# A change to a kernel

A Trainium2 kernel in raw Bass. Each change is traced through the code before it is run; then its result is given, and at the end why.

## The inputs

From the reference program:

~~~python
D_MODEL = 2048
BATCH = 1
SEQ = 256
DEPTH = 1
MIX_WIDTH = D_MODEL
DIFF_WIDTH = MIX_WIDTH // 2
SB_WIDTH = MIX_WIDTH - DIFF_WIDTH
DIFF_HEADS = 4
DIFF_QK_DIM = DIFF_WIDTH // (2 * DIFF_HEADS)
DIFF_V_DIM = 2 * DIFF_QK_DIM
SB_HEADS = 8
SB_HEAD_DIM = SB_WIDTH // SB_HEADS
D_FF = ((8 * D_MODEL // 3 + 255) // 256) * 256
ROPE_THETA = 500000.0
ROPE_DIM = DIFF_QK_DIM // 4
Q_BLOCK = 128
EPS = 1e-5
DIFF_QK_COLS = DIFF_HEADS * DIFF_QK_DIM
DIFF_V_COLS = DIFF_HEADS * DIFF_V_DIM
IN_COLS = 4 * DIFF_QK_COLS + DIFF_V_COLS + 3 * SB_WIDTH
kernel_name = "hybrid_diffattn_stickbreaking_macaron"
_drawn_inputs = setup_inputs
def setup_inputs(seed: int = 0) -> dict:
    key = jax.random.key(seed)
    ks = jax.random.split(key, 24)
    f32 = jnp.float32
    nrm = lambda k, shape, s: jax.random.normal(k, shape, f32) * s
    gain = lambda k, n: 1.0 + 0.01 * jax.random.normal(k, (DEPTH, n), f32)
    return {
        "x": jax.random.normal(ks[0], (BATCH, SEQ, D_MODEL), f32),
        "ffn1_norm": gain(ks[1], D_MODEL),
        "ffn1_w_gate": nrm(ks[2], (DEPTH, D_MODEL, D_FF), D_MODEL ** -0.5),
        "ffn1_w_up": nrm(ks[3], (DEPTH, D_MODEL, D_FF), D_MODEL ** -0.5),
        "ffn1_w_down": nrm(ks[4], (DEPTH, D_FF, D_MODEL), D_FF ** -0.5),
        "mix_norm": gain(ks[5], D_MODEL),
        "w_in": nrm(ks[6], (DEPTH, D_MODEL, IN_COLS), D_MODEL ** -0.5),
        "q_norm": gain(ks[7], DIFF_QK_DIM),
        "k_norm": gain(ks[8], DIFF_QK_DIM),
        "lambda_q1": nrm(ks[9], (DEPTH, DIFF_QK_DIM), 0.1),
        "lambda_k1": nrm(ks[10], (DEPTH, DIFF_QK_DIM), 0.1),
        "lambda_q2": nrm(ks[11], (DEPTH, DIFF_QK_DIM), 0.1),
        "lambda_k2": nrm(ks[12], (DEPTH, DIFF_QK_DIM), 0.1),
        "subln": gain(ks[13], DIFF_V_DIM),
        "w_out": nrm(ks[14], (DEPTH, MIX_WIDTH, D_MODEL), MIX_WIDTH ** -0.5),
        "ffn2_norm": gain(ks[15], D_MODEL),
        "ffn2_w_gate": nrm(ks[16], (DEPTH, D_MODEL, D_FF), D_MODEL ** -0.5),
        "ffn2_w_up": nrm(ks[17], (DEPTH, D_MODEL, D_FF), D_MODEL ** -0.5),
        "ffn2_w_down": nrm(ks[18], (DEPTH, D_FF, D_MODEL), D_FF ** -0.5),
        "final_norm": gain(ks[19], D_MODEL),
    }
def setup_inputs(seed=0):
    import zlib
    import numpy as np
    out = dict(_drawn_inputs(seed))
    spreads = {}
    factors = {'ffn1_norm': 8.0,
     'mix_norm': 5.838,
     'q_norm': 23.653,
     'k_norm': 23.969,
     'lambda_q1': 3.513,
     'subln': 64.0,
     'ffn2_norm': 44.51,
     'final_norm': 33.894,
     'lambda_q2': 6.841,
     'lambda_k2': 3.734}
    for name, (base, spread) in spreads.items():
        noise = np.random.default_rng([zlib.crc32(name.encode()), seed]).standard_normal(out[name].shape)
        drawn = base * np.exp(spread * noise) if base else spread * noise
        out[name] = __import__('jax').numpy.asarray(drawn.astype(out[name].dtype))
    for name, factor in factors.items():
        out[name] = (out[name] * factor).astype(out[name].dtype)
    return out
~~~

## The kernel

This version passes the check below. Parts that the changes do not touch are left out, as marked.

~~~python
from contextlib import ExitStack
import concourse.bass as bass
from concourse import mybir
F32 = mybir.dt.float32
F32R = mybir.dt.float32r
ALU = mybir.AluOpType
ACT = mybir.ActivationFunctionType
AX_X = mybir.AxisListType.X
P = 128
STRIP = 256
EPS = 1e-5
LAMBDA_INIT = 0.2
NEG = -1e30
# ... lines 14 to 20 left out
NORM_MIX, NORM_FFN2, NORM_FINAL = 1, 2, 3
def columns(table):
    at, out = 0, {}
# ... lines 24 to 27 left out
def hybrid_layer(nc, x_t, params, consts, ffn1_gate, ffn1_up, ffn1_down, w_in, w_out,
# ... lines 29 to 31 left out
    T = x_t.shape[2]
    KB = D // P
    NS = D // STRIP
# ... lines 35 to 37 left out
    phases = []
    s = g = r = 0
    ff_parts = []
    at = 0
# ... lines 42 to 61 left out
    for n, ph in enumerate(phases):
# ... lines 63 to 72 left out
    sb = lambda kind, p: (("sb_v", 4 + p, sb0 + 2 * (SBW // STRIP) + p) if kind == "v" else
                          ("sb_qk", 2 * p + (kind == "k"), sb0 + (kind == "k") * (SBW // STRIP) + p))
# ... lines 75 to 99 stand in the diff
        def sem(name):
            return ctx.enter_context(nc.semaphore(name))
        x_res = sbuf("x_res", [NS, 2, T])
        x_split = sbuf("x_split", [NS, 2, 2, T], F32R)
        h_split = sbuf("h_split", [NS, 2, 2, T], F32R)
# ... lines 105 to 107 left out
        strip_sum = sbuf("strip_sum", [2, 2, T])
        squares = sbuf("squares", [2, 2, T])
# ... lines 110 to 116 stand in the diff
        param_at, param_n = columns(PARAM_COLS)
        const_sb = sbuf("const_sb", [const_n])
        param_sb = sbuf("param_sb", [param_n])
# ... lines 120 to 127 stand in the diff
        lam_diff = sbuf("lam_diff", [1])
        neg_lam = sbuf("neg_lam", [1])
        warm = sbuf("warm", [2])
        qk = sbuf("qk", [4, 2, T])
        v = sbuf("v", [2, 2, STRIP])
# ... lines 133 to 147 stand in the diff
        first_squares = [qk[:, st, :, :] for st in range(4)] + [head_out[:, h, :, :] for h in range(2)] + \
                        [squares[:, h, :, :] for h in range(2)]
        psum = ctx.enter_context(nc.psum_tensor("psum", [P, 8, 512], F32))
# ... lines 151 to 167 left out
        psum_freed = sem("psum_freed")
# ... lines 169 to 180 left out
        norm_mean = sem("norm_mean")
        norm_power = sem("norm_power")
        norm_diag = sem("norm_diag")
        norm_spread_done = sem("norm_spread_done")
        norm_ready = sem("norm_ready")
        prepared = sem("prepared")
# ... lines 187 to 193 left out
        lam_exped = sem("lam_exped")
# ... lines 195 to 209 stand in the diff
        max_step = sem("max_step")
        exped = sem("exped")
        weight_step = sem("weight_step")
        first_map_scaled = sem("first_map_scaled")
# ... lines 214 to 227 stand in the diff
        sb_abs = sem("sb_abs")
        sb_z = sem("sb_z")
# ... lines 230 to 244 left out
        used_value = lambda c: USED_CREDIT + c + 1
# ... lines 246 to 256 stand in the diff
            a, b = int(first), n - int(last)
# ... lines 258 to 268 left out
        def both(ap):
            return ap.unsqueeze(1).broadcast_to([ap.shape[0], 2, ap.shape[1]])
# ... lines 271 to 314 left out
        def _(pool):
# ... lines 316 to 326 left out
            def power(out, in_, done):
                nc.gpsimd.tensor_tensor(out, in_, const("minus_half").broadcast_to(out.shape), ALU.pow).then_inc(done, 1)
            def norm_rstd(n):
                pool.wait_ge(norm_mean, n + 1)
# ... lines 331 to 365 stand in the diff
            norm_rstd(NORM_FINAL)
            pool.wait_ge(x_hi_made, 8 * NORM_FINAL + NS)
            pool.wait_ge(norm_ready, NORM_FINAL + 1)
# ... lines 369 to 372 left out
        def _(act):
# ... lines 374 to 489 left out
            def sb_hi_parts(p):
                act.wait_ge(sb_values_done, p + 1)
                nc.scalar.activation(h_split[:, 4 + p, :, 0, :], psum[:, 4:6, 0:256], ACT.Copy).then_inc(sb_hi, 1)
# ... lines 493 to 501 stand in the diff
                        nc.scalar.activation(lam_exp[:, :], psum[:, 4, 0:2], ACT.Exp).then_inc(lam_exped, 1)
# ... lines 503 to 512 left out
                def scale_first_map(p):
                    act.wait_ge(exped, 2 * p + 2)
                    act.wait_ge(weight_step, 3 * p + 1)
                    for h in range(2):
                        for b, (lo, hi) in enumerate(((0, 128), (128, 384))):
                            ins = nc.scalar.activation(prob[:, h, lo:hi], prob[:, h, lo:hi], ACT.Copy,
                                                       scale=inv_sum[:, h, b:b + 1])
                    ins.then_inc(first_map_scaled, 1)
# ... lines 521 to 535 stand in the diff
                    act.wait_ge(sb_scores_done, p + 1)
                    got = psum[:, 4:6, 0:384]
                    nc.scalar.activation(softplus, got, ACT.Abs, scale=SCALE).then_inc(sb_abs, 1)
                    nc.scalar.activation(z, got, ACT.Copy, scale=SCALE).then_inc(sb_z, 1)
                    act.wait_ge(sb_abs, p + 1)
                    nc.scalar.activation(softplus, softplus, ACT.Exp, scale=-1.0).then_inc(sb_log, 1)
# ... lines 542 to 546 left out
                for cc, kind, n in pe_steps:
                    if kind == "scores":
                        after[cc + 2].append((exps_1, n))
                        after[cc + 3].append((exps_2, n))
# ... lines 551 to 560 stand in the diff
                        after[cc].append((sb_exp, n))
                    if kind == "sb_values" and cc < 48:
                        after[cc].append((sb_hi_parts, n))
                for m, (kind, n, _) in enumerate(mix_strips):
                    s = ph["s0"] + m
                    for half in range(2):
                        cc = 2 * m + half
                        if half:
                            if kind in ("diff_qk", "sb_qk"):
                                copy_lo(s, m % 2, 1.0)
                            else:
                                act.wait_ge(chunk_used, used_value(2 * s + 1))
                                act.wait_ge(psum_freed, freed_value(s - 1))
                                act.wait_ge(norm_power, NORM_MIX + 1)
                                for b in range(2):
                                    ins = nc.scalar.activation(lo_sum[:, m % 2, b, :], psum[:, 2 * (m % 2) + b, 256:512],
                                                               ACT.Copy, scale=rstd_tok[:, b:b + 1])
# ... lines 578 to 587 stand in the diff
# ... lines 588 to 592 left out
        def _(dve):
# ... lines 594 to 625 left out
            def norm_means(n):
                dve.wait_ge(norm_done, n + 1)
                nc.vector.tensor_scalar(mean_sq[:, 0:2], psum[:, 4:6, 0], 1.0 / D, EPS, ALU.mult, ALU.add).then_inc(norm_mean, 1)
                if n != NORM_FINAL:
                    clear_sum()
            def norm_diagonal(n):
# ... lines 632 to 641 stand in the diff
                dve.wait_ge(norm_ready, n + 1)
            dve.wait_ge(params_landed, 16)
            lam = param("lambda").rearrange("p (a b) -> p a b", b=2)
            nc.vector.tensor_tensor(lam_in[:, :], lam[:, :, 0], lam[:, :, 1], ALU.mult).then_inc(lam_ready, 1)
            nc.vector.tensor_scalar(subln_gain[:, :], param("subln"), 1.0 - LAMBDA_INIT, None, ALU.mult)
            for st in range(NS):
# ... lines 648 to 653 left out
                cols = slice(2 * q * STRIP, 2 * (q + 1) * STRIP)
                nc.vector.tensor_tensor(w_split[:, c, 1, cols], w_raw[:, c, cols], w_split[:, c, 0, cols].bitcast(F32),
                                        ALU.subtract).then_inc(lo_made if q % 2 else even_lo, 1)
# ... lines 657 to 666 stand in the diff
                dve.wait_ge(lam_ready, 2)
                nc.vector.tensor_scalar(neg_lam[:, :], lam_diff[:, :], -LAMBDA_INIT, None, ALU.add).then_inc(lam_ready, 1)
# ... lines 669 to 740 left out
            def sb_lo_parts(p):
                dve.wait_ge(sb_hi, p + 1)
                nc.vector.tensor_tensor(h_split[:, 4 + p, :, 1, :], psum[:, 4:6, 0:256],
# ... lines 744 to 771 stand in the diff
                    stt(prob[:, :, :], psum[:, 4:8, 0:384], SCALE, mask, ALU.mult, ALU.add).then_inc(scored, 1)
                def maxima(p):
                    dve.wait_ge(scored, p + 1)
# ... lines 775 to 790 left out
                def weights(p):
                    dve.wait_ge(weight_step, 3 * p + 2)
                    dve.wait_ge(first_map_scaled, p + 1)
                    for h in range(2):
                        for b, (lo, hi) in enumerate(((0, 128), (128, 384))):
                            ins = stt(prob[:, h, lo:hi], prob[:, 2 + h, lo:hi], inv_sum[:, 2 + h, b:b + 1],
# ... lines 797 to 819 stand in the diff
# ... lines 820 to 828 left out
                def sb_exponent(p):
                    dve.wait_ge(sb_sums_done, p + 1)
                    nc.vector.tensor_tensor(sb_weight, z, psum[:, 6:8, 0:384], ALU.subtract).then_inc(sb_expo, 1)
                    dve.wait_ge(sb_expo, 2 * p + 1)
# ... lines 833 to 854 stand in the diff
                        after[cc].append((sb_exponent, n))
                    if kind == "sb_values" and cc < 48:
                        after[cc].append((sb_lo_parts, n))
                for cc, kind, n in pe_steps:
                    if kind == "scores":
                        after[cc].append((masked, n))
# ... lines 861 to 869 stand in the diff
                    for half in range(2):
                        cc = 2 * m + half
# ... lines 872 to 879 stand in the diff
                                    out = v[:, b, n % 2, :] if kind == "diff_v" else v[:, b, 0, :]
# ... lines 881 to 884 left out
                                ins.then_inc(psum_freed, 1)
# ... lines 886 to 901 stand in the diff
            dve.wait_ge(x_hi_made, 8 * NORM_FINAL + NS)
            for lo, hi in DVE_OUT:
                nc.vector.tensor_tensor(x_blocks[:, lo:hi, :], x_blocks[:, lo:hi, :],
                                        rstd[:, :].unsqueeze(1).broadcast_to([P, hi - lo, T]), ALU.mult).then_inc(out_ready, 1)
        @block.tensor
        def _(pe):
# ... lines 908 to 961 left out
            def x_strips(n, second):
                return lambda k: (x_ready, 8 * n + (HALF_K * second + k) // 2 + 1) if k % 2 == 0 else None
            def wait_banks(kind, n):
                for e in sorted(before[(kind, n)]):
                    pe.wait_ge(*bank_freed[e[0]](e[1]))
            def norm(n):
# ... lines 968 to 976 left out
                if n == NORM_FINAL:
                    for b in range(2):
                        pe.wait_ge(last_squared, b + 1)
# ... lines 980 to 996 stand in the diff
                    s = ph["s0"] + 2 * i
                    pe.wait_ge(psum_freed, s + 1)
# ... lines 999 to 1011 left out
            def residual(ph):
# ... lines 1013 to 1019 left out
                def body(i):
                    for j in range(2):
# ... lines 1022 to 1037 left out
                            merged_chunk(2 * s + 1, 2 * j + 1, j, kn, True, h_block(1), last_ready, last_block)
# ... lines 1039 to 1051 stand in the diff
                for c in range(4):
# ... lines 1053 to 1064 left out
            def weighted_values(out, v0, v1, weights):
                mm(out, v0, weights[:, 0:T], start=True, stop=False)
                return mm(out[:, P:T], v1, weights[:, T:384], start=False, stop=True)
            def values(p):
                pe.wait_ge(turn_copied, p + 1)
                pe.wait_ge(v_ready, 2 * p + 2)
# ... lines 1071 to 1089 stand in the diff
                for h in range(2):
                    q, k = qk[:, 0, h, :], qk[:, 1, h, :]
                    mm(psum[:, 4 + h, 0:T], k[:, 0:P], q, start=True, stop=True)
# ... lines 1093 to 1110 left out
            def lambda_sums(_):
                pe.wait_ge(lam_ready, 1)
# ... lines 1113 to 1121 stand in the diff
                    for half in range(2):
                        if half == 0:
# ... lines 1124 to 1130 stand in the diff
            for ph in phases:
# ... lines 1132 to 1137 stand in the diff
    import numpy as np
    key, tok = np.arange(P), np.arange(256)
    c = {"ones": np.ones((P, P)), "ident": np.eye(P), "tri": key[:, None] >= key[None, :]}
    diag = np.where(key[:, None] >= key[None, :], 0.0, NEG)
    c["causal"] = np.concatenate([diag, np.zeros((P, P)), diag], axis=1)
    after = key[None, :] > key[:, None]
# ... lines 1144 to 1157 left out
    blocks = width // P
    x_t = np.ascontiguousarray(np.asarray(x)[0].T.reshape(blocks, P, tokens).transpose(1, 0, 2))
    column = lambda a: np.asarray(a).reshape(-1, P).T
    swapped = lambda a: np.concatenate([np.asarray(a)[..., 16:32], np.asarray(a)[..., 0:16], np.asarray(a)[..., 32:]], axis=-1)
# ... lines 1162 to 1173 left out
    got = r.results[0]["out_t"]
    return np.ascontiguousarray(got.transpose(1, 0, 2).reshape(width, tokens).T)[None]
~~~

## The check

Each version is built for the chip and then run in the instruction-level simulator with its race detector on. The run must end, and the outputs must be finite and agree with the reference within bounds. A version can fail by a data race, a semaphore race, a deadlock, NaN or inf, wrong values, a read of memory that it has not written, or a refusal by the build. The simulator fills memory that was never written with NaN and refuses most reads of bytes that still belong to an earlier tile. The race detector takes semaphore waits and drains, with what follows from them, as order. Queue order serves between TensorE's matmuls and transposes, except in the row-tile case below; on another engine it does not order a compute instruction's write after an earlier compute instruction's read, whatever the distance. It also counts as data races, when nothing orders them, two engines on one PSUM bank and 32-partition quadrant, reads included; two matmuls from different row tiles of one tiling mode into one bank and quadrant; and two Pool instructions in which different Q7 cores both read or both write the same 16 partitions, the cores being counted from each operand's start partition. A wait on an engine's compute instruction covers its earlier compute instructions. Most reads of SBUF or PSUM bytes last written under another tensor's name are refused, padding included.

## Change 1, to the kernel above

~~~diff
--- before.py
+++ after.py
@@ -75,25 +75,28 @@
     for kind, p in (("q", 0), ("k", 0), ("v", 0), ("q", 1), ("k", 1), ("v", 1),
                     ("q", 2), ("k", 2), ("q", 3), ("k", 3), ("v", 2), ("v", 3)):
         mix_strips.append(sb(kind, p))
-    pe_steps = [(1, "norm", NORM_MIX), (2, "norm_spread", NORM_MIX), (3, "qk_norm", 0), (4, "qk_spread", 0)]
-    for n, m in enumerate((1, 2, 3, 6, 7, 8, 9), start=1):
-        pe_steps += [(2 * m + 2, "qk_norm", n), (2 * m + 3, "qk_spread", n)]
+    pe_steps = [(1, "norm", NORM_MIX), (2, "norm_spread", NORM_MIX)]
+    qk_strip = (0, 1, 2, 3, 6, 7, 8, 9)
+    for n, m in enumerate(qk_strip):
+        pe_steps.append((2 * m + 3, "qk_turn", n))
     pe_steps.append((11, "lambda", 0))
     for p in range(2):
         pe_steps += [(12 * p + 10, "scores", p), (12 * p + 15, "turn", p), (12 * p + 16, "values", p),
-                     (12 * p + 17, "out_norm", p), (12 * p + 18, "out_spread", p)]
+                     (12 * p + 18, "out_turn", p)]
     for p, (a, b, c) in enumerate(((29, 31, 33), (34, 36, 38), (40, 42, 46), (44, 46, 48))):
         pe_steps += [(a, "sb_scores", p), (b, "sb_sums", p), (c, "sb_values", p)]
-    rank = {"values": 0, "sb_values": 0, "qk_spread": 0, "out_spread": 0}
+    rank = {"values": 0, "sb_values": 0, "qk_turn": 0, "out_turn": 0}
     pe_steps.sort(key=lambda e: (e[0], rank.get(e[1], 1)))
-    banks = {"lambda": "X", "norm": "X", "norm_spread": "Y", "qk_norm": "X", "qk_spread": "Y", "scores": "XY",
-             "turn": "X", "values": "Y", "out_norm": "X", "out_spread": "Y", "sb_scores": "X", "sb_sums": "Y", "sb_values": "X"}
+    bank_sets = {"lambda": "4", "norm": "45", "norm_spread": "6", "scores": "4567", "turn": "45", "values": "67",
+                 "out_turn": "45", "sb_scores": "45", "sb_sums": "67", "sb_values": "45"}
+    qk_bank = lambda n: 6 if n % 2 == 0 else 4
+    banks_of = lambda step: str(qk_bank(step[1])) if step[0] == "qk_turn" else bank_sets[step[0]]
     order = [("norm", 0), ("norm_spread", 0)] + [e[1:] for e in pe_steps]
     order += [(kind, n) for n in (NORM_FFN2, NORM_FINAL) for kind in ("norm", "norm_spread")]
     before = {}
     for n, step in enumerate(order):
-        before[step] = {next(e for e in reversed(order[:n]) if b in banks[e[0]])
-                        for b in banks[step[0]] if any(b in banks[e[0]] for e in order[:n])}
+        before[step] = {next(e for e in reversed(order[:n]) if b in banks_of(e))
+                        for b in banks_of(step) if any(b in banks_of(e) for e in order[:n])}
     with ExitStack() as ctx:
         def sbuf(name, shape, dt=F32):
             return ctx.enter_context(nc.sbuf_tensor(name, [P, *shape], dt))
@@ -110,7 +113,7 @@
         silu_out = sbuf("silu_out", [2, T])
         square_sum = sbuf("square_sum", [2, T])
         mean_sq = sbuf("mean_sq", [4])
-        diag = sbuf("diag", [4, P])
+        diag = sbuf("diag", [2, P])
         rstd = sbuf("rstd", [T])
         rstd_tok = sbuf("rstd_tok", [2])
         const_at, const_n = columns(CONST_COLS)
@@ -120,8 +123,10 @@
         const = lambda name: const_sb[:, const_at[name][0]:const_at[name][1]]
         param = lambda name: param_sb[:, param_at[name][0]:param_at[name][1]]
         gain = param("gain").rearrange("p (n k) -> p n k", n=4)
-        cos_gain = sbuf("cos_gain", [2, T])
-        sin_gain = sbuf("sin_gain", [2, T])
+        rope_gain = sbuf("rope_gain", [2, 2, T])
+        rope_tok = sbuf("rope_tok", [2, 2, 2, 32])
+        rest_gain = sbuf("rest_gain", [2])
+        eps_mean = sbuf("eps_mean", [2, 2])
         subln_gain = sbuf("subln_gain", [2])
         lam_in = sbuf("lam_in", [2])
         lam_exp = sbuf("lam_exp", [2])
@@ -133,15 +138,20 @@
         prob = sbuf("prob", [4, 384])
         prob_t = sbuf("prob_t", [2, 384])
         head_out = sbuf("head_out", [2, 2, T])
-        roped = sbuf("roped", [2, 2, T])
-        partner = sbuf("partner", [2, T])
-        head_mean = sbuf("head_mean", [4])
-        head_rstd = sbuf("head_rstd", [4])
+        normed = sbuf("normed", [2, 2, T])
+        turned_cos = sbuf("turned_cos", [2, 2, 32])
+        turned_sin = sbuf("turned_sin", [2, 2, 32])
+        head_sq = sbuf("head_sq", [2, 4])
+        out_sq_sum = sbuf("out_sq_sum", [4])
+        head_mean = sbuf("head_mean", [2, 4])
+        head_rstd = sbuf("head_rstd", [2, 4])
+        out_mean_sq = sbuf("out_mean_sq", [4])
+        out_rstd = sbuf("out_rstd", [4])
         seg_max = sbuf("seg_max", [4, 3])
         neg_max = sbuf("neg_max", [4, 2])
         exp_sum = sbuf("exp_sum", [4, 2])
         inv_sum = sbuf("inv_sum", [4, 2])
-        out_sq = prob[:, 0:3, :].rearrange("p a b -> p (a b)")[:, 0:1024].rearrange("p (h d t) -> p h d t", h=2, d=2)
+        out_sq = prob[:, 0:3, :].rearrange("p a b -> p (a b)")[:, 0:1024].rearrange("p (h b d) -> p h b d", h=2, b=2)
         z = prob[:, 0:2, :]
         softplus = prob[:, 2:4, :]
         sb_weight = prob_t[:, :, :]
@@ -195,15 +205,15 @@
         mix_scaled = sem("mix_scaled")
         v_ready = sem("v_ready")
         qk_squared = sem("qk_squared")
-        qk_cosined = sem("qk_cosined")
-        qk_normed = sem("qk_normed")
+        rope_turned = sem("rope_turned")
+        rope_ready = sem("rope_ready")
+        eps_ready = sem("eps_ready")
         qk_mean_done = sem("qk_mean_done")
-        qk_partnered = sem("qk_partnered")
-        qk_sined = sem("qk_sined")
+        qk_products = sem("qk_products")
         qk_roped = sem("qk_roped")
         qk_power_done = sem("qk_power_done")
-        qk_diag = sem("qk_diag")
-        qk_spread_done = sem("qk_spread_done")
+        qk_normed = sem("qk_normed")
+        qk_turned = sem("qk_turned")
         qk_ready = sem("qk_ready")
         scores_done = sem("scores_done")
         scored = sem("scored")
@@ -214,14 +224,11 @@
         turned = sem("turned")
         turn_copied = sem("turn_copied")
         values_done = sem("values_done")
-        out_copied = sem("out_copied")
         out_squared = sem("out_squared")
-        out_summed = sem("out_summed")
         out_mean = sem("out_mean")
         out_power_done = sem("out_power_done")
-        out_diag = sem("out_diag")
-        out_spread_done = sem("out_spread_done")
         out_normed = sem("out_normed")
+        out_turned = sem("out_turned")
         out_hi = sem("out_hi")
         diff_ready = sem("diff_ready")
         sb_scores_done = sem("sb_scores_done")
@@ -246,11 +253,10 @@
         freed_value = lambda s: FREED_CREDIT + s + 1
         bank_freed = {
             "lambda": lambda n: (lam_exped, 1), "norm": lambda n: (norm_mean, n + 1),
-            "norm_spread": lambda n: (norm_ready, n + 1), "qk_spread": lambda n: (qk_ready, n + 1),
-            "out_spread": lambda n: (out_normed, n + 1),
-            "qk_norm": lambda n: (qk_mean_done, n + 1), "scores": lambda n: (scored, n + 1),
-            "turn": lambda n: (turn_copied, n + 1), "values": lambda n: (out_squared, n + 1),
-            "out_norm": lambda n: (out_mean, n + 1), "sb_scores": lambda n: (sb_z, n + 1),
+            "norm_spread": lambda n: (norm_ready, n + 1), "qk_turn": lambda n: (qk_ready, n + 1),
+            "out_turn": lambda n: (diff_ready, n + 1), "scores": lambda n: (scored, n + 1),
+            "turn": lambda n: (turn_copied, n + 1), "values": lambda n: (out_normed, n + 1),
+            "sb_scores": lambda n: (sb_z, n + 1),
             "sb_sums": lambda n: (sb_expo, 2 * n + 1), "sb_values": lambda n: (sb_ready, n + 1),
         }
         def loop(eng, n, body, first=False, last=False, unroll=1):
@@ -331,35 +337,16 @@
                 power(rstd_tok[:, :], mean_sq[:, 0:2], norm_power)
             norm_rstd(0)
             norm_rstd(NORM_MIX)
-            pool.wait_ge(prepared, 2)
-            def rotary(n):
-                pool.wait_ge(mix_scaled, n + 1)
-                if n > 1:
-                    pool.wait_ge(qk_ready, n - 1)
-                nc.gpsimd.tensor_tensor(roped[:, n % 2, :, :], strip_sum[:, n % 2, :, :], both(cos_gain[:, (n % 4) // 2, :]),
-                                        ALU.mult).then_inc(qk_cosined, 1)
-                pool.wait_ge(qk_partnered, n + 1)
-                nc.gpsimd.tensor_tensor(partner[0:32, :, :], partner[0:32, :, :], both(sin_gain[0:32, (n % 4) // 2, :]),
-                                        ALU.mult).then_inc(qk_sined, 1)
-                pool.wait_ge(qk_cosined, n + 1)
-                pool.wait_ge(qk_sined, n + 1)
-                nc.gpsimd.tensor_tensor(roped[0:32, n % 2, :, :], roped[0:32, n % 2, :, :], partner[0:32, :, :],
-                                        ALU.add).then_inc(qk_roped, 1)
             def qk_power(n):
                 pool.wait_ge(qk_mean_done, n + 1)
-                power(head_rstd[:, :], head_mean[:, :], qk_power_done)
+                power(head_rstd[:, n % 2, :], head_mean[:, n % 2, :], qk_power_done)
             def out_power(p):
                 pool.wait_ge(out_mean, p + 1)
-                power(head_rstd[:, :], head_mean[:, :], out_power_done)
-            for n in range(4):
-                rotary(n)
-                qk_power(n)
-            for n in range(4, 6):
-                rotary(n)
+                power(out_rstd[:, :], out_mean_sq[:, :], out_power_done)
+            for n in range(6):
                 qk_power(n)
             out_power(0)
             for n in range(6, 8):
-                rotary(n)
                 qk_power(n)
             out_power(1)
             norm_rstd(NORM_FFN2)
@@ -493,9 +480,19 @@
             def mix(ph):
                 after = {cc: [] for cc in range(48)}
                 def qk_square(n):
-                    act.wait_ge(mix_scaled, n + 1)
-                    nc.scalar.activation(squares[:, n % 2, :, :], strip_sum[:, n % 2, :, :],
-                                         ACT.Square).then_inc(qk_squared, 1)
+                    j = qk_strip[n] % 2
+                    act.wait_ge(psum_freed, freed_value(ph["s0"] + qk_strip[n]))
+                    for b in range(2):
+                        for h in range(2):
+                            cols = slice(h * P, (h + 1) * P)
+                            ins = nc.scalar.activation(squares[:, j, b, cols], strip_sum[:, j, b, cols], ACT.Square,
+                                                       accum_out=head_sq[:, n % 2, 2 * b + h:2 * b + h + 1])
+                    ins.then_inc(qk_squared, 1)
+                def qk_gain(n):
+                    act.wait_ge(qk_turned, n + 1)
+                    kind = (n % 4) // 2
+                    nc.scalar.activation(qk[:, n % 4, :, :], psum[:, qk_bank(n), :].rearrange("p (h t) -> p h t", h=2),
+                                         ACT.Copy, scale=rest_gain[:, kind:kind + 1]).then_inc(qk_ready, 1)
                 def exps(p, maps):
                     if (p, maps[0]) == (0, 0):
                         act.wait_ge(lam_ones, 1)
@@ -521,15 +518,18 @@
                 def turn_copy(p):
                     act.wait_ge(turned, p + 1)
                     nc.scalar.activation(prob_t[:, :, :], psum[:, 4:6, 0:384], ACT.Copy).then_inc(turn_copied, 1)
-                def out_copy(p):
+                def out_square(p):
                     act.wait_ge(values_done, p + 1)
-                    got = psum[:, 6:8, :].rearrange("p h (d t) -> p h d t", d=2)
-                    nc.scalar.activation(head_out[:, :, :, :], got, ACT.Copy).then_inc(out_copied, 1)
-                    nc.scalar.activation(out_sq, got, ACT.Square).then_inc(out_squared, 1)
+                    for h in range(2):
+                        for b in range(2):
+                            ins = nc.scalar.activation(out_sq[:, h, b, :], psum[:, 6 + h, b * T:(b + 1) * T], ACT.Square,
+                                                       accum_out=out_sq_sum[:, 2 * h + b:2 * h + b + 1])
+                    ins.then_inc(out_squared, 1)
                 def out_hi_parts(p):
-                    act.wait_ge(out_normed, p + 1)
+                    act.wait_ge(out_turned, p + 1)
+                    got = psum[:, 4:6, :].rearrange("p h (d t) -> p h d t", d=2)
                     for d in range(2):
-                        ins = nc.scalar.activation(h_split[:, 2 * p:2 * p + 2, d, 0, :], head_out[:, :, d, :], ACT.Copy,
+                        ins = nc.scalar.activation(h_split[:, 2 * p:2 * p + 2, d, 0, :], got[:, :, d, :], ACT.Copy,
                                                    scale=subln_gain[:, d:d + 1])
                     ins.then_inc(out_hi, 1)
                 def sb_logs(p):
@@ -551,10 +551,12 @@
                         after[cc + 4].append((scale_first_map, n))
                     if kind == "turn":
                         after[cc].append((turn_copy, n))
+                    if kind == "qk_turn":
+                        after[cc].append((qk_gain, n))
                     if kind == "values":
-                        after[cc].append((out_copy, n))
-                    if kind == "out_spread":
-                        after[cc + 1].append((out_hi_parts, n))
+                        after[cc].append((out_square, n))
+                    if kind == "out_turn":
+                        after[cc].append((out_hi_parts, n))
                     if kind == "sb_scores":
                         after[cc].append((sb_logs, n))
                     if kind == "sb_sums":
@@ -578,10 +580,8 @@
                                 ins.then_inc(lo_copied, 1)
                         c = 2 * ph["s0"] + cc + 2
                         hi_parts(c, c // 4, c % 4, HALF_K)
-                        if half and kind == "diff_qk" and m:
+                        if half and kind == "diff_qk":
                             qk_square(n)
-                        if cc == 2:
-                            qk_square(0)
                         for task, p in after[cc]:
                             task(p)
             for ph in phases:
@@ -632,10 +632,13 @@
                 if n == 0:
                     dve.wait_ge(norm_consts_landed, 16)
                 dve.wait_ge(norm_power, n + 1)
-                diagonal(2, rstd_tok[:, :], norm_diag)
-            def diagonal(blocks, values, done):
-                nc.vector.tensor_tensor(diag[:, 0:blocks, :], const("ident").unsqueeze(1).broadcast_to([P, blocks, P]),
-                                        values.unsqueeze(2).broadcast_to([P, blocks, P]), ALU.mult).then_inc(done, 1)
+                nc.vector.tensor_tensor(diag[:, :, :], const("ident").unsqueeze(1).broadcast_to([P, 2, P]),
+                                        rstd_tok[:, :].unsqueeze(2).broadcast_to([P, 2, P]), ALU.mult).then_inc(norm_diag, 1)
+            def eps_means():
+                dve.wait_ge(norm_mean, NORM_MIX + 1)
+                nc.vector.tensor_scalar(eps_mean[:, :, :], mean_sq[:, 0:2].unsqueeze(2).broadcast_to([P, 2, 2]), EPS, None,
+                                        ALU.mult).then_inc(eps_ready, 1)
+                dve.wait_ge(eps_ready, 1)
             def norm_copy(n):
                 dve.wait_ge(norm_spread_done, n + 1)
                 nc.vector.tensor_copy(rstd[:, :], psum[:, 6, 0:T]).then_inc(norm_ready, 1)
@@ -657,10 +660,18 @@
             def prepare():
                 dve.wait_ge(consts_landed, 16)
                 for n, name in enumerate(("q_norm", "k_norm")):
-                    nc.vector.tensor_scalar(cos_gain[:, n, :], const("cos"), param(name), None, ALU.mult)
                     swapped = param_at[("q_swapped", "k_swapped")[n]]
-                    nc.vector.tensor_scalar(sin_gain[0:32, n, :], const("sin")[0:32, :], param_sb[0:32, swapped[0]:swapped[1]],
-                                            None, ALU.mult).then_inc(prepared, 1)
+                    nc.vector.tensor_scalar(rope_gain[0:32, n, 0, :], const("cos")[0:32, :], param(name)[0:32, :], None, ALU.mult)
+                    nc.vector.tensor_scalar(rope_gain[0:32, n, 1, :], const("sin")[0:32, :], param_sb[0:32, swapped[0]:swapped[1]],
+                                            None, ALU.mult)
+                    nc.vector.tensor_copy(rest_gain[:, n:n + 1], param(name)).then_inc(prepared, 1)
+                dve.wait_ge(prepared, 2)
+                nc.vector.memset(rest_gain[0:32, :], 1.0).then_inc(prepared, 1)
+            def copy_rope():
+                dve.wait_ge(rope_turned, 1)
+                nc.vector.tensor_copy(rope_tok[:, :, :, :, :].rearrange("p n c b d -> p (n c b d)"),
+                                      psum[:, 6, 0:256]).then_inc(rope_ready, 1)
+                dve.wait_ge(rope_ready, 1)
             def finish_lambda():
                 dve.wait_ge(lam_exped, 1)
                 nc.vector.tensor_tensor(lam_diff[:, :], lam_exp[:, 1:2], lam_exp[:, 0:1], ALU.subtract).then_inc(lam_ready, 1)
@@ -744,28 +755,36 @@
                                         h_split[:, 4 + p, :, 0, :].bitcast(F32), ALU.subtract).then_inc(sb_ready, 1)
             def mix(ph):
                 after = {cc: [] for cc in range(50)}
-                def partners(n):
-                    dve.wait_ge(mix_scaled, n + 1)
-                    if n:
-                        dve.wait_ge(qk_roped, n)
-                    swap = [(i + 16) % 32 for i in range(32)]
-                    nc.vector.stream_shuffle(partner[0:32, :, :].rearrange("p h t -> p (h t)"),
-                                             strip_sum[0:32, n % 2, :, :].rearrange("p h t -> p (h t)"),
-                                             swap).then_inc(qk_partnered, 1)
+                def by_head(j):
+                    return strip_sum[:, j, :, :].rearrange("p b (h d) -> p b h d", h=2)
+                def qk_rope(n):
+                    j = qk_strip[n] % 2
+                    u = by_head(j)
+                    kind = (n % 4) // 2
+                    table = lambda c, d0, d1: rope_tok[:, kind, c, :, d0:d1].unsqueeze(2).broadcast_to([P, 2, 2, d1 - d0])
+                    dve.wait_ge(psum_freed, freed_value(ph["s0"] + qk_strip[n]))
+                    nc.vector.tensor_tensor(turned_cos[:, :, :, :], u[:, :, :, 0:32], table(0, 0, 32), ALU.mult)
+                    nc.vector.tensor_tensor(turned_sin[:, :, :, 0:16], u[:, :, :, 16:32], table(1, 0, 16), ALU.mult)
+                    nc.vector.tensor_tensor(turned_sin[:, :, :, 16:32], u[:, :, :, 0:16], table(1, 16, 32),
+                                            ALU.mult).then_inc(qk_products, 1)
                 def qk_means(n):
-                    dve.wait_ge(qk_normed, n + 1)
-                    nc.vector.tensor_scalar(head_mean[:, :], psum[:, 4, 0:4], 1.0 / P, EPS,
-                                            ALU.mult, ALU.add).then_inc(qk_mean_done, 1)
-                def qk_diagonal(n):
+                    dve.wait_ge(qk_squared, n + 1)
+                    stt(head_mean[:, n % 2, :].rearrange("p (b h) -> p b h", b=2),
+                        head_sq[:, n % 2, :].rearrange("p (b h) -> p b h", b=2), 1.0 / P, eps_mean[:, :, :],
+                        ALU.mult, ALU.add).then_inc(qk_mean_done, 1)
+                    j = qk_strip[n] % 2
+                    dve.wait_ge(qk_products, n + 1)
+                    nc.vector.tensor_tensor(by_head(j)[:, :, :, 0:32], turned_cos[:, :, :, :], turned_sin[:, :, :, :],
+                                            ALU.add).then_inc(qk_roped, 1)
+                def qk_normalize(n):
+                    j = qk_strip[n] % 2
                     dve.wait_ge(qk_power_done, n + 1)
-                    diagonal(4, head_rstd[:, :], qk_diag)
-                def spread_rstd():
-                    return psum[:, 6, :].rearrange("p (h t) -> p h t", h=2)
-                def qk_finish(n):
-                    dve.wait_ge(qk_spread_done, n + 1)
                     dve.wait_ge(qk_roped, n + 1)
-                    nc.vector.tensor_tensor(qk[:, n % 4, :, :], roped[:, n % 2, :, :], spread_rstd(),
-                                            ALU.mult).then_inc(qk_ready, 1)
+                    if n > 1:
+                        dve.wait_ge(qk_turned, n - 1)
+                    nc.vector.tensor_tensor(normed[:, n % 2, :, :].rearrange("p b (h d) -> p b h d", h=2), by_head(j),
+                                            head_rstd[:, n % 2, :].rearrange("p (b h) -> p b h", b=2).unsqueeze(3).broadcast_to(
+                                                [P, 2, 2, P]), ALU.mult).then_inc(qk_normed, 1)
                 def masked(p):
                     dve.wait_ge(scores_done, p + 1)
                     mask = const("causal").unsqueeze(1).broadcast_to([P, 4, 384])
@@ -797,23 +816,19 @@
                                       prob[:, h, lo:hi], ALU.mult, ALU.add)
                     ins.then_inc(weight_step, 1)
                 def out_means(p):
-                    dve.wait_ge(out_summed, p + 1)
-                    nc.vector.tensor_scalar(head_mean[:, :], psum[:, 4, 0:4], 1.0 / (2 * P), EPS, ALU.mult,
+                    dve.wait_ge(out_squared, p + 1)
+                    nc.vector.tensor_scalar(out_mean_sq[:, :], out_sq_sum[:, :], 1.0 / (2 * P), EPS, ALU.mult,
                                             ALU.add).then_inc(out_mean, 1)
-                def out_diagonal(p):
+                def out_normalize(p):
                     dve.wait_ge(out_power_done, p + 1)
-                    diagonal(4, head_rstd[:, :], out_diag)
-                def out_finish(p):
-                    dve.wait_ge(out_spread_done, p + 1)
-                    dve.wait_ge(out_copied, p + 1)
-                    for h in range(2):
-                        ins = nc.vector.tensor_tensor(head_out[:, h, :, :], head_out[:, h, :, :], both(psum[:, 6, h * T:(h + 1) * T]),
-                                                      ALU.mult)
-                    ins.then_inc(out_normed, 1)
+                    nc.vector.tensor_tensor(head_out[:, :, :, :], psum[:, 6:8, :].rearrange("p h (b d) -> p h b d", b=2),
+                                            out_rstd[:, :].rearrange("p (h b) -> p h b", h=2).unsqueeze(3).broadcast_to(
+                                                [P, 2, 2, T]), ALU.mult).then_inc(out_normed, 1)
                 def out_lo_parts(p):
                     dve.wait_ge(out_hi, p + 1)
+                    got = psum[:, 4:6, :].rearrange("p h (d t) -> p h d t", d=2)
                     for d in range(2):
-                        ins = stt(h_split[:, 2 * p:2 * p + 2, d, 1, :], head_out[:, :, d, :], subln_gain[:, d:d + 1],
+                        ins = stt(h_split[:, 2 * p:2 * p + 2, d, 1, :], got[:, :, d, :], subln_gain[:, d:d + 1],
                                   h_split[:, 2 * p:2 * p + 2, d, 0, :].bitcast(F32), ALU.mult, ALU.subtract)
                     ins.then_inc(diff_ready, 1)
                 def diagonals(ap):
@@ -833,22 +848,19 @@
                     nc.vector.tensor_tensor(diagonals(sb_weight), diagonals(sb_weight), on_diagonals("strict_neg"),
                                             ALU.add).then_inc(sb_expo, 1)
                 early = {cc: [] for cc in range(50)}
-                for cc, kind, n in sorted(pe_steps, key=lambda e: (e[0], e[1] != "out_spread", e[1] != "qk_norm")):
+                for cc, kind, n in pe_steps:
                     if kind == "norm":
                         early[cc].append((norm_means, n))
                         after[cc].append((norm_diagonal, n))
-                    if kind == "qk_norm":
-                        early[cc].append((qk_means, n))
-                        after[cc].append((qk_diagonal, n))
-                        after[cc - 1].insert(0, (partners, n))
-                    if kind == "qk_spread":
-                        after[cc].append((qk_finish, n))
-                    if kind == "out_norm":
-                        early[cc].append((out_means, n))
-                        after[cc].append((out_diagonal, n))
-                    if kind == "out_spread":
-                        after[cc].append((out_finish, n))
-                        after[cc + 2].append((out_lo_parts, n))
+                    if kind == "qk_turn":
+                        after[cc - 2].append((qk_rope, n))
+                        early[cc - 1].append((qk_means, n))
+                        after[cc - 1].append((qk_normalize, n))
+                    if kind == "values":
+                        early[cc + 1].append((out_means, n))
+                        after[cc + 1].append((out_normalize, n))
+                    if kind == "out_turn":
+                        after[cc + 1].append((out_lo_parts, n))
                     if kind == "sb_scores":
                         after[cc].append((sb_softplus, n))
                     if kind == "sb_sums":
@@ -861,9 +873,9 @@
                         after[cc + 1].append((maxima, n))
                         after[cc + 3].append((inverses, n))
                         after[cc + 4].append((weights, n))
-                def mix_scale(kind, n, j):
-                    out = strip_sum[:, j, :, :] if kind == "diff_qk" else qk[:, n % 2, :, :]
-                    nc.vector.tensor_tensor(out, strip_sum[:, j, :, :], both(rstd[:, :]), ALU.mult).then_inc(mix_scaled, 1)
+                def mix_scale(n, j):
+                    nc.vector.tensor_tensor(qk[:, n % 2, :, :], strip_sum[:, j, :, :], both(rstd[:, :]),
+                                            ALU.mult).then_inc(mix_scaled, 1)
                 for m, (kind, n, _) in enumerate(mix_strips):
                     s = ph["s0"] + m
                     j = m % 2
@@ -872,8 +884,8 @@
                         if half:
                             if kind in ("diff_qk", "sb_qk"):
                                 add_halves(s, j)
-                                if m:
-                                    mix_scale(kind, n, j)
+                                if kind == "sb_qk":
+                                    mix_scale(n, j)
                             else:
                                 dve.wait_ge(lo_copied, s + 1)
                                 for b in range(2):
@@ -886,16 +898,19 @@
                         c = 2 * ph["s0"] + cc + 2
                         for task, p in early[cc]:
                             task(p)
+                        if cc == 1:
+                            eps_means()
                         lo_parts(c, c % 4, HALF_K)
                         if cc == 2:
                             norm_copy(NORM_MIX)
-                            mix_scale("diff_qk", 0, 0)
                         for task, p in after[cc]:
                             task(p)
             for ph in phases:
                 {"ffn_in": ffn_in, "residual": residual, "mix": mix}[ph["kind"]](ph)
                 if ph is phases[1]:
                     prepare()
+                if ph is phases[3]:
+                    copy_rope()
             norm_means(NORM_FINAL)
             norm_diagonal(NORM_FINAL)
             norm_copy(NORM_FINAL)
@@ -980,17 +995,22 @@
                         for t in range(2):
                             ins = add(squares[:, 1, b, :], t, False, b == 1)
                 ins.then_inc(norm_done, 1)
-            def spread(kind, n, blocks, ready, done):
-                pe.wait_ge(ready, n + 1)
-                wait_banks(kind, n)
-                mm(psum[:, 6, 0:blocks * P], const("ones"), diag[:, 0:blocks, :].rearrange("p b t -> p (b t)"),
-                   start=True, stop=True).then_inc(done, 1)
             def norm_spread(n):
-                spread("norm_spread", n, 2, norm_diag, norm_spread_done)
-            def qk_spread(n):
-                spread("qk_spread", n, 4, qk_diag, qk_spread_done)
-            def out_spread(p):
-                spread("out_spread", p, 4, out_diag, out_spread_done)
+                pe.wait_ge(norm_diag, n + 1)
+                wait_banks("norm_spread", n)
+                mm(psum[:, 6, 0:T], const("ones"), diag[:, :, :].rearrange("p b t -> p (b t)"),
+                   start=True, stop=True).then_inc(norm_spread_done, 1)
+            def turn_rope():
+                pe.wait_ge(prepared, 3)
+                for e in sorted(before[("norm_spread", NORM_MIX)]):
+                    pe.wait_ge(*bank_freed[e[0]](e[1]))
+                for n in range(2):
+                    for c in range(2):
+                        for b in range(2):
+                            at = 128 * n + 64 * c + 32 * b
+                            ins = nc.tensor.transpose(psum[:, 6, at:at + 32], rope_gain[0:32, n, c, b * P:(b + 1) * P],
+                                                      const("ident")[0:32, 0:32])
+                ins.then_inc(rope_turned, 1)
             def ffn_in(ph):
                 n = ph["norm"]
                 def body(i):
@@ -1039,13 +1059,15 @@
                         else:
                             chunk(2 * s + 1, 2 * j + 1, j, kn, True, h_block(1), block_ready=last_ready)
                 loop(pe, ph["bodies"], body, first=ph["g0"] is None, last=ph["norm"] == NORM_FINAL, unroll=2)
-            def qk_norm(n):
-                pe.wait_ge(qk_squared, n + 1)
-                wait_banks("qk_norm", n)
-                for b in range(4):
-                    ins = mm(psum[:, 4, b:b + 1], squares[:, n % 2, b // 2, (b % 2) * P:(b % 2 + 1) * P],
-                             const("ones")[:, 0:1], start=True, stop=True)
-                ins.then_inc(qk_normed, 1)
+            def qk_turn(n):
+                pe.wait_ge(qk_normed, n + 1)
+                wait_banks("qk_turn", n)
+                for h in range(2):
+                    for b in range(2):
+                        at = h * T + b * P
+                        ins = nc.tensor.transpose(psum[:, qk_bank(n), at:at + P], normed[:, n % 2, b, h * P:(h + 1) * P],
+                                                  const("ident"))
+                ins.then_inc(qk_turned, 1)
             def scores(p):
                 pe.wait_ge(qk_ready, 4 * p + 4)
                 wait_banks("scores", p)
@@ -1071,19 +1093,20 @@
                 pe.wait_ge(psum_freed, freed_value(mix_s0 + 6 * p + 5))
                 wait_banks("values", p)
                 for h in range(2):
+                    mm(psum[:, 6 + h, 0:T], prob_t[:, h, 0:P], v[:, 0, h, :], start=True, stop=True)
+                    mm(psum[:, 6 + h, T:2 * T], prob_t[:, h, P:T], v[:, 0, h, :], start=True, stop=False)
+                    ins = mm(psum[:, 6 + h, T:2 * T], prob_t[:, h, T:384], v[:, 1, h, :], start=False, stop=True)
+                ins.then_inc(values_done, 1)
+            def out_turn(p):
+                pe.wait_ge(out_normed, p + 1)
+                wait_banks("out_turn", p)
+                for h in range(2):
                     for d in range(2):
-                        cols = slice(d * P, (d + 1) * P)
-                        ins = weighted_values(psum[:, 6 + h, d * T:(d + 1) * T], v[:, 0, h, cols], v[:, 1, h, cols],
-                                              prob_t[:, h, :])
-                ins.then_inc(values_done, 1)
-            def out_norm(p):
-                pe.wait_ge(out_squared, p + 1)
-                wait_banks("out_norm", p)
-                for b in range(4):
-                    for d in range(2):
-                        ins = mm(psum[:, 4, b:b + 1], out_sq[:, b // 2, d, (b % 2) * P:(b % 2 + 1) * P],
-                                 const("ones")[:, 0:1], start=d == 0, stop=d == 1)
-                ins.then_inc(out_summed, 1)
+                        for b in range(2):
+                            at = d * T + b * P
+                            ins = nc.tensor.transpose(psum[:, 4 + h, at:at + P], head_out[:, h, b, d * P:(d + 1) * P],
+                                                      const("ident"))
+                ins.then_inc(out_turned, 1)
             def sb_scores(p):
                 pe.wait_ge(mix_scaled, 8 + 2 * p + 2)
                 wait_banks("sb_scores", p)
@@ -1113,9 +1136,8 @@
                 wait_banks("lambda", 0)
                 mm(psum[:, 4, 0:2], const("ones"), lam_in[:, :], start=True, stop=True).then_inc(lam_ones, 1)
             mix_s0 = next(ph["s0"] for ph in phases if ph["kind"] == "mix")
-            steps = {"lambda": lambda_sums, "norm": norm, "norm_spread": norm_spread, "qk_norm": qk_norm, "qk_spread": qk_spread,
-                     "out_spread": out_spread, "scores": scores, "turn": turn, "values": values,
-                     "out_norm": out_norm, "sb_scores": sb_scores, "sb_sums": sb_sums, "sb_values": sb_values}
+            steps = {"lambda": lambda_sums, "norm": norm, "norm_spread": norm_spread, "qk_turn": qk_turn,
+                     "scores": scores, "turn": turn, "values": values, "out_turn": out_turn, "sb_scores": sb_scores, "sb_sums": sb_sums, "sb_values": sb_values}
             def mix(ph):
                 for m, (kind, _, _) in enumerate(mix_strips):
                     s = ph["s0"] + m
@@ -1124,7 +1146,7 @@
                             pe.wait_ge(psum_freed, s + 1)
                         c = 2 * s + half
                         chunk(c, c % 4, m % 2, HALF_K, half == 1, x_block(half),
-                              block_ready=x_strips(NORM_MIX, half) if m == 0 else None, still=kind in ("diff_v", "sb_v"))
+                              block_ready=x_strips(NORM_MIX, half) if m == 0 else None, still=kind != "sb_qk")
                         for cc, step, n in pe_steps:
                             if cc == 2 * m + half:
                                 steps[step](n)
@@ -1132,6 +1154,8 @@
                 {"ffn_in": ffn_in, "residual": residual, "mix": mix}[ph["kind"]](ph)
                 if ph is phases[1]:
                     pe.wait_ge(consts_landed, 16)
+                if ph is phases[2]:
+                    turn_rope()
             norm(NORM_FINAL)
             norm_spread(NORM_FINAL)
 def _constants():
~~~

### Trace

1. Hunks in order.
- Hunk 1: `pe_steps` drops `qk_norm`, `qk_spread`, `out_norm`, `out_spread`. It adds `qk_turn` at 2m+3 and `out_turn` at 12p+18, with PSUM bank sets "4", "45", "6", "67", "4567".
- Hunks 2-4: `diag` shrinks. `rope_gain`, `rope_tok`, `rest_gain`, `eps_mean`, `normed`, `turned_cos`, `turned_sin`, `head_sq` and others are new.
- Hunks 5-7: semaphores and the `bank_freed` table.
- Pool hunk: `rotary` goes; the powers stay.
- ACT hunks: `qk_square` with `accum_out`, `qk_gain`, `out_square`, `out_hi_parts` reading banks 4-5.
- DVE hunks: `eps_means`, `prepare`, `copy_rope`, `qk_rope`, `qk_means`, `qk_normalize`, `out_normalize`, `out_lo_parts`; `mix_scale` runs only for `sb_qk`.
- PE hunks: `turn_rope`, `qk_turn`, `values` token-major, `out_turn`, `still=kind != "sb_qk"`.

2. Space. `diag` gives back 1024 B and `partner` 2048 B. `rope_tok` takes 1024 B and the two `turned` buffers 1024 B; `rope_gain` and `normed` replace equal sizes; the small vectors add under 200 B. The total falls.

3. Schedule after sorting: norm 1, norm_spread 2, qk_turn 0..3 at 3, 5, 7, 9, scores0 10, lambda 11, qk_turn4 and turn0 15, values0 16, qk_turn5 17, out_turn0 18, qk_turn6 19, qk_turn7 21, scores1 22, turn1 27, values1 28, sb_scores0 29, out_turn1 30, sb_sums0 31.

4. Who writes `rope_tok` before `qk_rope`? `prepare` writes `rope_gain[0:32]` and raises `prepared` to 2. It then waits, memsets `rest_gain[0:32]` and raises it to 3. `turn_rope` waits `prepared` 3 and norm_ready 1, the last user of bank 6 being norm_spread 0. Columns 128n+64c+32b fill 0..255 in the order n, c, b, d that `copy_rope` copies. `copy_rope` waits `rope_ready` 1 before a later `norm_diag` can release the next write of bank 6. All sources start at partition 0, so one row tile is used. Closed.

5. Is the arithmetic the same? The unscaled u is divided by sqrt(mean(u²) + EPS·mean_sq), which equals normalising u·rstd with EPS, since `mean_sq` already holds 1/rstd². The sine product takes u[16:32] against entries 0:16 and u[0:16] against 16:32, the old swap. `rest_gain` is 1 on partitions 0-31 and the gain elsewhere. The values match.

6. First trip, n=0, m=0. At cc 1 DVE adds the halves, takes the norm means, forms `eps_mean` and runs `qk_rope(0)`. ACT's `qk_square(0)` waits `psum_freed`. At cc 2 `qk_means(0)` waits qk_squared 1 and qk_products 1 before overwriting `strip_sum[..., 0:32]`, so ACT's read is finished. `qk_normalize(0)` waits power 1 and roped 1. PE at cc 3 waits qk_normed 1 and norm_ready 2. ACT's `qk_gain(0)` follows. No cycle. `add_halves` itself is left out; that its `psum_freed` increment follows the `strip_sum` write rests on unseen lines.

7. Can `add_halves` two strips later overwrite `strip_sum[:, j]` under the read in `qk_normalize`? Queue order on DVE would not serve. PE's `qk_turn(n)` at 2m+3 waits `qk_normed` n+1, and the later strip's sum needs PE's chunk 2m+5, issued after that wait. `normed` is guarded by `qk_turned` n-1, and `turned_cos` by the `qk_roped` wait in `qk_normalize`. `head_rstd[n%2]` is rewritten by Pool only after `qk_mean_done` n+1, which follows DVE's earlier normalise.

8. Middle trip, cc 15 to 19. qk_turn4 takes bank 6 after scored 1; turn0 takes banks 4-5 after lam_exped 1 and scored 1. values0 waits qk_ready 5, given by ACT's `after[15]`. qk_turn5 waits turn_copied 1. out_turn0 waits qk_ready 6 and out_normed 1. qk_turn6 waits out_normed 1. Pool's order (powers 0-5, out 0, 6, 7, out 1) matches DVE's means at 16, 17, 18, 20, 29. ACT's hi read of banks 4-5 finishes (`out_hi`) before DVE's lo read, and `diff_ready` frees them for qk_turn7. The Trainium skill's PSUM page makes any two engines on one bank and quadrant a collision, reads included; each pair here has a wait between it.

9. `values` now opens two groups in one bank. The first, columns 0:T, is complete before the second's start=True, which clears bits and not data. Closed.

10. Do the counts of `mix_scaled` still fit? Before, `mix_scale` ran for every `diff_qk` strip (8, strip 0 at cc 2) and every `sb_qk` strip (8), a total of 16. The old waits were `mix_scaled, n + 1` for n 0..7, then `pe.wait_ge(mix_scaled, 8 + 2 * p + 2)` for the second mixer: 10, 12, 14, 16. These agree with 8 + 8 increments.

11. After the change the call is under `if kind == "sb_qk": mix_scale(n, j)`, and the strip-0 call `mix_scale("diff_qk", 0, 0)` is deleted. The printed `mix_strips` give q and k for p 0..3, so there are 8 increments in the whole kernel. The `diff_qk` strips now pass through `qk_rope`, `qk_means` and `qk_normalize`, which raise `qk_products`, `qk_mean_done`, `qk_roped` and `qk_normed`, never `mix_scaled`.

12. The PE line in `sb_scores` is a context line of the diff and still asks for `8 + 2 * p + 2`. The `sb_qk` strips are m = 12, 13, 15, 16, 18, 19, 20, 21. At cc 29, p = 0: strips 12 and 13 have been scaled, value 2, and the wait asks for 10.

13. Could the value climb to 10 while PE waits? Later increments need the sums of strips 15 and up, whose chunks (cc 30 onward) PE issues only after `sb_scores(0)`. The value stays at 2. Even with every strip done it would end at 8. A hidden credit cannot fill this, because the old waits n + 1 were each tied to a strip's own increment from 1 up.

14. Consequence: PE stops at `mix_scaled` >= 10. ACT stops in `sb_logs(0)` on sb_scores_done 1, and DVE and Pool stop on work that PE never issues.

15. A remaining place: `out_square(1)` leaves its dump in `prob`, and `sb_logs(0)` would write `softplus` over it on ACT. PE's bank wait before `sb_scores` is now only turn_copied 2. That write lies behind the wait of step 12 and is not reached.

16. Weighing: the work before cc 29 closes on printed waits, apart from the unseen body of `add_halves`. The `mix_scaled` wait cannot be met on any schedule. The forecast is a hang at `sb_scores(0)`.

Verdict before the run: it deadlocks (chance of passing: 3 in 100).

### Result

The version deadlocked.

~~~text
DeadlockException: Deadlock detected!
simulate(): machine quiescent with 24 timeline(s) still parked — deadlock:
  core 0 I-1844: parked on SemWait { wait: SyncWait { sync_type: semaphore, id: 185, ant_name: Some("sb_scores_done"), wait_mode: sem_ge_imm, wait_value: Some(1), wait_reg: None }, receive_overhead_ns: 8 }
  core 0 I-3880: parked on SemWait { wait: SyncWait { sync_type: semaphore, id: 188, ant_name: Some("sb_log"), wait_mode: sem_ge_imm, wait_value: Some(2), wait_reg: None }, receive_overhead_ns: 7 }
[cut]
~~~

## Trying a fix

Steps 10 to 14 found it: I-1844, parked on `sb_scores_done` at 1, fits ACT in `sb_logs(0)`, behind PE's wait for `mix_scaled` 10 when only 2 can come. The cut message names no `mix_scaled`. The offset 8 must go; step 15's overwrite of `prob` also needs a wait.

~~~diff
--- before.py
+++ after.py
@@ -535,4 +535,5 @@
                 def sb_logs(p):
                     act.wait_ge(sb_scores_done, p + 1)
+                    act.wait_ge(out_squared, 2)
                     got = psum[:, 4:6, 0:384]
                     nc.scalar.activation(softplus, got, ACT.Abs, scale=SCALE).then_inc(sb_abs, 1)
@@ -1109,5 +1110,5 @@
                 ins.then_inc(out_turned, 1)
             def sb_scores(p):
-                pe.wait_ge(mix_scaled, 8 + 2 * p + 2)
+                pe.wait_ge(mix_scaled, 2 * p + 2)
                 wait_banks("sb_scores", p)
                 for h in range(2):
~~~

`mix_scaled` reaches 2, 4, 6 and 8 after strips 13, 16, 19 and 21, just what the four `sb_scores` calls now ask. `out_squared` reaches 2 from `out_square(1)`, which ACT issues at cc 28, before `sb_logs(0)` at cc 29, so the added wait closes no cycle and orders `z` and `softplus` after the dump. No space changes. The risk is the work after cc 29, which has not run yet, and a wait on `mix_scaled` in a left-out line. Chance of passing: 78 in 100.

The patched version passed the check.

The run confirms that the schedule past cc 29 ends with right values; the patched version was not run on a chip. The new `mix_scaled` count cures the hang and gives up no part of the change. No run tested `act.wait_ge(out_squared, 2)` alone, so "also needs a wait" is not proven for the check; it holds ACT only until its own squares have landed. The printed code shows no further place to mend.

## Why change 1 failed

The rule is that a wait for at least a count needs a value that increments issued without its help can reach. It comes from the code. The Trainium skill's "Debugging Trainium Hangs" lists unsatisfiable semaphore waits as a cause of kernel hangs, so a chip would hang too (not run).

Before the change the constant 8 stood for the eight `diff_qk` increments, all made before the first `sb_qk` strip.

The trace in hindsight. The forecast was right. Steps 10 to 13 decided it, and they hold.

Step 15's open place is real in the printed lines: the dump fills the first 1024 floats of `prob`. `softplus` starts at float 768 and overlaps it in 256 floats; `z` fills floats 0 to 767 and overlaps it in all 768. Before the change, PE's bank wait for `sb_scores(0)` was on `out_mean` 2, which follows `out_squared` 2. After it, the only printed wait on `out_squared` is DVE's in `out_means`, and neither ACT nor PE waits on it before `sb_logs(0)`. The failing run stopped before these writes; the patched version adds the wait. Whether the check would have objected without it is not shown.

Step 6, and step 7 where it relies on the strip sums, rested on the left-out body of `add_halves`. The patched version's pass supports them in the simulator only.

To carry over. When a change removes or narrows the calls that increment a semaphore, recount every remaining wait on it, above all waits whose constant folds in the removed producers. Also check which later writes were ordered only through a removed step's bank wait.
